# Row softmax of attention logits with a clipped relative-position bias

A Trainium2 kernel in Tile, and a series of changes to it. Each change is traced through the code, then its result is given.

Each of the 128 partitions owns 264 consecutive rows of one batch and head, and the rows are processed in groups of `R` through the buffers `L[0]` to `L[BUFS - 1]`. The vector engine first builds the strip `F`, a sliding table of the clipped bias, with its temporaries placed in the last `L`, and `made` holds back the load of that buffer until the strip is done. For each group the vector engine adds a window of `F`, the scalar engine takes the exponential in place with row sums in `tot[u]`, and the vector engine multiplies by the reciprocals. The sync engine stores the group and gpsimd reloads the buffer. Counting semaphores order all of it: `loaded[u]` is a rising count, while `added`, `summed`, `inverted`, `scaled` and `stored[u]` are taken back after each wait.

## The reference

~~~python
import numpy as np
def setup_inputs():
    B, H, S = (2, 8, 2112)
    max_rel = 16
    return {'logits': np.random.randn(B, H, S, S).astype(np.float32), 'rel_bias': np.random.randn(H, 2 * max_rel + 1).astype(np.float32)}
def reference(logits, rel_bias):
    B, H, S, _ = logits.shape
    max_rel = 16
    pos = np.arange(S)
    rel = pos[:, None] - pos[None, :]
    rel_clipped = np.clip(rel, -max_rel, max_rel) + max_rel
    bias = rel_bias[:, rel_clipped].copy()
    logits = logits + bias[None, :, :, :]
    logits = logits - logits.max(axis=-1, keepdims=True)
    exp = np.exp(logits)
    return (exp / exp.sum(axis=-1, keepdims=True)).astype(np.float32)
import numpy as _np_drawn
_drawn = setup_inputs
def setup_inputs():
    _np_drawn.random.seed(92544728)
    return _drawn()
~~~

## The kernel

This version passes the check below.

~~~python
from contextlib import ExitStack
import concourse.bass as bass
import concourse.tile as tile
from concourse import bass_utils, mybir
from concourse._compat import with_exitstack
FP32 = mybir.dt.float32
INT32 = mybir.dt.int32
EXP = mybir.ActivationFunctionType.Exp
ALU = mybir.AluOpType
@with_exitstack
def kernel_body(
    ctx: ExitStack,
    tc: tile.TileContext,
    logits: bass.AP,
    rel_bias: bass.AP,
    out: bass.AP,
):
    nc = tc.nc
    P = 128
    B, H, S, S2 = logits.shape
    assert S == S2
    MR = 16
    W = 2 * MR + 1
    Q = P // (B * H)
    T = S // Q
    assert Q * B * H == P and T * Q == S and T % W == 0
    M = T // W
    R = 4
    PARTS = [(0, 2), (2, R)]
    BUFS = 6
    N = T // R
    assert N * R == T and N % BUFS == 0 and R % 2 == 0
    FW = S + T - 1
    NB = (FW - 2 * MR) // W
    assert NB * W + 2 * MR == FW
    RS = R * S
    const = ctx.enter_context(tc.tile_pool(name="const", bufs=1))
    F = const.tile([P, FW], FP32, tag="F", name="F")
    rbP = const.tile([P, W], FP32, tag="rbP", name="rbP")
    one = const.tile([P, 1], FP32, tag="one", name="one")
    L = [const.tile([P, RS], FP32, tag=f"L{u}", name=f"L{u}") for u in range(BUFS)]
    tot = [const.tile([P, R], FP32, tag=f"tot{u}", name=f"tot{u}") for u in range(BUFS)]
    qi, mm, qm, eq, lt, gt, rest = (
        L[BUFS - 1][:, NB * m : NB * (m + 1)] for m in range(7)
    )
    qi = qi.bitcast(INT32)
    mm = mm.bitcast(INT32)
    def rows(t, start, run=RS):
        return bass.AP(
            tensor=t.tensor, offset=t.offset + start * S, ap=[[T * S, P], [1, run]]
        )
    section = ctx.enter_context(tc.tile_critical(name="rows"))
    loaded = [nc.alloc_semaphore(f"loaded{u}") for u in range(BUFS)]
    stored = [nc.alloc_semaphore(f"stored{u}") for u in range(BUFS)]
    table = nc.alloc_semaphore("table")
    blocks_ready = nc.alloc_semaphore("blocks_ready")
    strip = nc.alloc_semaphore("strip")
    first = nc.alloc_semaphore("first")
    made = nc.alloc_semaphore("made")
    added = nc.alloc_semaphore("added")
    summed = nc.alloc_semaphore("summed")
    inverted = nc.alloc_semaphore("inverted")
    scaled = nc.alloc_semaphore("scaled")
    def take(eng, sem, v):
        eng.wait_ge(sem, v).then_inc(sem, -v)
    def load(eng, u, start):
        eng.dma_start(out=L[u][:], in_=rows(logits, start)).then_inc(loaded[u], 16)
    def store(eng, u, start):
        take(eng, scaled, 1)
        eng.dma_start(out=rows(out, start), in_=L[u][:]).then_inc(stored[u], 16)
    def reload(eng, u, start):
        take(eng, stored[u], 16)
        load(eng, u, start)
    def add(eng, u, r0, r1, start):
        x = L[u]
        x3 = bass.AP(
            tensor=x.tensor,
            offset=x.offset + (r1 - 1) * S,
            ap=[[list(x.ap[0])[0], P], [-S, r1 - r0], [1, S]],
        )
        F3 = bass.AP(
            tensor=F.tensor,
            offset=(F.offset + T - r1) - start,
            ap=[[list(F.ap[0])[0], P], [1, r1 - r0], [1, S]],
        )
        eng.tensor_tensor(out=x3, in0=x3, in1=F3, op=ALU.add).then_inc(added, 1)
    def exps(eng, u):
        for r0, r1 in PARTS:
            take(eng, added, 1)
            for i in range(r0, r1):
                x = L[u][:, i * S : (i + 1) * S]
                e = eng.activation(out=x, in_=x, func=EXP, accum_out=tot[u][:, i : i + 1])
            e.then_inc(summed, 1)
    def vec(eng, u, start, loads):
        eng.wait_ge(loaded[u], loads)
        for r0, r1 in PARTS:
            add(eng, u, r0, r1, start)
        for r0, r1 in PARTS:
            take(eng, summed, 1)
            t = tot[u][:, r0:r1]
            eng.reciprocal(out=t, in_=t).then_inc(inverted, 1)
            take(eng, inverted, 1)
            for i in range(r0, r1):
                x = L[u][:, i * S : (i + 1) * S]
                e = eng.tensor_scalar_mul(out=x, in0=x, scalar1=tot[u][:, i : i + 1])
        e.then_inc(scaled, 1)
    def passes(eng, n0, body):
        with eng.Fori(0, ((N - n0) // BUFS - 1) * 8 + 1, 8) as i:
            for n in range(n0, n0 + BUFS):
                body(n % BUFS, i * (BUFS * R // 8) + n * R, i * 2 + 16 * (n // BUFS + 1))
    def strip_of(eng):
        assert M * Q & (M * Q - 1) == 0
        low = rbP[:, W - 1 : W]
        high = rbP[:, 0:1]
        pitch = list(F.ap[0])[0]
        blocks = bass.AP(tensor=F.tensor, offset=F.offset + MR, ap=[[pitch, P], [W, NB], [1, W]])
        rev = bass.AP(
            tensor=rbP.tensor,
            offset=rbP.offset + W - 1,
            ap=[[list(rbP.ap[0])[0], P], [0, NB], [-1, W]],
        )
        def wide(t):
            return bass.AP(
                tensor=t.tensor, offset=t.offset, ap=[[list(t.ap[0])[0], P], [1, NB], [0, W]]
            )
        def step(ins):
            ins.then_inc(strip, 1)
            take(eng, strip, 1)
        take(eng, blocks_ready, 2)
        step(eng.tensor_single_scalar(out=qi, in_=qi, scalar=M * Q - 1, op=ALU.bitwise_and))
        step(eng.tensor_tensor(out=qm, in0=qi, in1=mm, op=ALU.subtract))
        for m, op in ((eq, ALU.is_equal), (lt, ALU.is_gt), (gt, ALU.is_lt)):
            step(eng.tensor_scalar(out=m, in0=qm, scalar1=0.0, scalar2=None, op0=op))
        take(eng, table, 16 * B)
        step(eng.tensor_scalar(out=rest, in0=lt, scalar1=low, scalar2=None, op0=ALU.mult))
        step(eng.tensor_copy(out=F[:, 0:MR], in_=low.to_broadcast([P, MR])))
        step(
            eng.scalar_tensor_tensor(
                out=rest, in0=gt, scalar=high, in1=rest, op0=ALU.mult, op1=ALU.add
            )
        )
        step(eng.tensor_copy(out=F[:, FW - MR : FW], in_=high.to_broadcast([P, MR])))
        step(eng.tensor_tensor(out=blocks, in0=wide(eq), in1=rev, op=ALU.mult))
        step(eng.tensor_tensor(out=blocks, in0=blocks, in1=wide(rest), op=ALU.add))
        eng.sem_inc(made, 1)
    def table_load(eng, bs):
        for b in bs:
            eng.dma_start(
                out=rbP[b * H * Q : (b + 1) * H * Q],
                in_=bass.AP(
                    tensor=rel_bias.tensor,
                    offset=rel_bias.offset,
                    ap=[[W, H], [0, Q], [1, W]],
                ),
            ).then_inc(table, 16)
    def row_load(eng, r0, m, sem):
        x = L[0]
        eng.dma_start(
            out=bass.AP(
                tensor=x.tensor,
                offset=x.offset + r0 * S,
                ap=[[list(x.ap[0])[0], P], [2 * S, m], [1, S]],
            ),
            in_=bass.AP(
                tensor=logits.tensor,
                offset=logits.offset + r0 * S,
                ap=[[T * S, P], [2 * S, m], [1, S]],
            ),
        ).then_inc(sem, 16)
    def sync_part(eng):
        row_load(eng, 0, R // 2, first)
        row_load(eng, 1, R // 2 - 1, first)
        eng.wait_ge(loaded[BUFS - 2], 16)
        passes(eng, 0, lambda u, start, loads: store(eng, u, start))
        for n in range(BUFS):
            take(eng, stored[n], 16)
    def gpsimd_part(eng):
        row_load(eng, R - 1, 1, loaded[0])
        eng.iota(qi, pattern=[[0, NB]], base=0, channel_multiplier=M).then_inc(
            blocks_ready, 1
        )
        eng.iota(mm, pattern=[[1, NB]], base=1 - M, channel_multiplier=0).then_inc(
            blocks_ready, 1
        )
        for n in range(1, BUFS):
            if n == BUFS - 1:
                take(eng, made, 1)
            load(eng, n, n * R)
        passes(eng, BUFS, lambda u, start, loads: reload(eng, u, start))
    def scalar_part(eng):
        table_load(eng, range(B))
        eng.activation(
            out=one, in_=nc.const_aps.tensor(0.0, [P, 1], FP32), func=EXP
        )
        passes(eng, 0, lambda u, start, loads: exps(eng, u))
    def vector_part(eng):
        strip_of(eng)
        take(eng, first, 32)
        passes(eng, 0, lambda u, start, loads: vec(eng, u, start, loads))
    sync_part(nc.sync)
    gpsimd_part(nc.gpsimd)
    scalar_part(nc.scalar)
    vector_part(nc.vector)
_INS = ['logits', 'rel_bias']
_OUTS = [((2, 8, 2112, 2112), 'float32')]
def kernel(**inputs):
    import numpy as _np
    import concourse.bacc as _bacc
    import concourse.tile as _tile
    from concourse import mybir as _mybir
    from concourse.bass_utils import run_bass_kernel_spmd as _run
    nc = _bacc.Bacc("TRN2", target_bir_lowering=False, num_devices=1)
    arrays, args = {}, []
    for name in _INS:
        a = _np.ascontiguousarray(inputs[name])
        if a.dtype.kind in "iu":
            a = a.astype(_np.int64)
        arrays[f"in_{name}_dram"] = a
        args.append(nc.dram_tensor(f"in_{name}_dram", a.shape, _mybir.dt.from_np(a.dtype), kind="ExternalInput").ap())
    for i, (shape, dtype) in enumerate(_OUTS):
        dt = _mybir.dt.from_np(_np.dtype(dtype))
        args.append(nc.dram_tensor(f"out_{i}_dram", shape, dt, kind="ExternalOutput").ap())
    with _tile.TileContext(nc) as tc:
        kernel_body(tc, *args)
    r = _run(nc, [arrays], core_ids=[0])
    got = tuple(r.results[0][f"out_{i}_dram"] for i in range(len(_OUTS)))
    return got[0]
~~~

## The check

Each version is built for the chip and then run in the instruction-level simulator with its race detector on. The run must end, and the outputs must be finite and agree with the reference within bounds. A version can fail by a data race (a PSUM bank conflict among them), a semaphore race, a deadlock, NaN or inf, wrong values, a read of memory that it has not written, or a refusal by the build. The simulator fills memory that was never written with NaN and refuses most reads of bytes that still belong to an earlier tile. Tile gives a tile its slot at its first write; tiles of one tag take their slots in the order in which the code first writes them, while other ready work may be reordered; a deadlock over slots is found when the kernel is built.

## Change 1, to the kernel above

~~~diff
--- before.py
+++ after.py
@@ -25,9 +25,9 @@
     T = S // Q
     assert Q * B * H == P and T * Q == S and T % W == 0
     M = T // W
-    R = 4
-    PARTS = [(0, 2), (2, R)]
-    BUFS = 6
+    R = 6
+    PARTS = [(0, 2), (2, 4), (4, R)]
+    BUFS = 4
     N = T // R
     assert N * R == T and N % BUFS == 0 and R % 2 == 0
     FW = S + T - 1
~~~

The change sets `R` to 6 with three entries in `PARTS` and reduces `BUFS` to 4. Two things are to be checked: whether the three `row_load` calls cover all six rows of `L[0]` with `first` reaching exactly 32, and whether `BUFS * R // 8` and `N % BUFS` keep `passes` visiting each group once.

`row_load` steps its rows by `2 * S`. With `R` = 6, `row_load(eng, 0, R // 2, first)` writes rows 0, 2 and 4, `row_load(eng, 1, R // 2 - 1, first)` writes rows 1 and 3, and gpsimd's `row_load(eng, R - 1, 1, loaded[0])` writes row 5. The two DMAs on `first` raise it by 16 each, so it reaches exactly the 32 that the vector engine takes. `vec` then waits for `loaded[0]` at 16, so all six rows have landed before `add`.

`N` is 264 / 6 = 44, and 44 % 4 is 0. `BUFS * R // 8` is 24 // 8 = 3 without remainder, so trip k with i = 8k starts at 24k + 6n for n from 0 to 3. Eleven trips give groups 0 to 43, ending at rows 258 to 263. gpsimd's ten trips with n from 4 to 7 reload groups 4 to 43.

Each group raises `added` and `summed` three times, once per entry of `PARTS`, and both consumers loop over the same `PARTS`. Four buffers of 50,688 bytes take 202,752 bytes per partition.

Verdict: it passes the check.

Result: the version passed the check.

## Change 2, on top of change 1

This one passes the check and is taken as given; later changes start from it.

~~~diff
--- before.py
+++ after.py
@@ -167,40 +167,41 @@
                 ap=[[T * S, P], [2 * S, m], [1, S]],
             ),
         ).then_inc(sem, 16)
-    def sync_part(eng):
-        row_load(eng, 0, R // 2, first)
-        row_load(eng, 1, R // 2 - 1, first)
-        eng.wait_ge(loaded[BUFS - 2], 16)
-        passes(eng, 0, lambda u, start, loads: store(eng, u, start))
-        for n in range(BUFS):
-            take(eng, stored[n], 16)
-    def gpsimd_part(eng):
-        row_load(eng, R - 1, 1, loaded[0])
-        eng.iota(qi, pattern=[[0, NB]], base=0, channel_multiplier=M).then_inc(
-            blocks_ready, 1
-        )
-        eng.iota(mm, pattern=[[1, NB]], base=1 - M, channel_multiplier=0).then_inc(
-            blocks_ready, 1
-        )
-        for n in range(1, BUFS):
-            if n == BUFS - 1:
-                take(eng, made, 1)
-            load(eng, n, n * R)
-        passes(eng, BUFS, lambda u, start, loads: reload(eng, u, start))
-    def scalar_part(eng):
-        table_load(eng, range(B))
-        eng.activation(
-            out=one, in_=nc.const_aps.tensor(0.0, [P, 1], FP32), func=EXP
-        )
-        passes(eng, 0, lambda u, start, loads: exps(eng, u))
-    def vector_part(eng):
-        strip_of(eng)
-        take(eng, first, 32)
-        passes(eng, 0, lambda u, start, loads: vec(eng, u, start, loads))
-    sync_part(nc.sync)
-    gpsimd_part(nc.gpsimd)
-    scalar_part(nc.scalar)
-    vector_part(nc.vector)
+    with nc.Block() as block:
+        @block.sync
+        def _(eng):
+            row_load(eng, 0, R // 2, first)
+            row_load(eng, 1, R // 2 - 1, first)
+            eng.wait_ge(loaded[BUFS - 2], 16)
+            passes(eng, 0, lambda u, start, loads: store(eng, u, start))
+            for n in range(BUFS):
+                take(eng, stored[n], 16)
+        @block.gpsimd
+        def _(eng):
+            row_load(eng, R - 1, 1, loaded[0])
+            eng.iota(qi, pattern=[[0, NB]], base=0, channel_multiplier=M).then_inc(
+                blocks_ready, 1
+            )
+            eng.iota(mm, pattern=[[1, NB]], base=1 - M, channel_multiplier=0).then_inc(
+                blocks_ready, 1
+            )
+            for n in range(1, BUFS):
+                if n == BUFS - 1:
+                    take(eng, made, 1)
+                load(eng, n, n * R)
+            passes(eng, BUFS, lambda u, start, loads: reload(eng, u, start))
+        @block.scalar
+        def _(eng):
+            table_load(eng, range(B))
+            eng.activation(
+                out=one, in_=nc.const_aps.tensor(0.0, [P, 1], FP32), func=EXP
+            )
+            passes(eng, 0, lambda u, start, loads: exps(eng, u))
+        @block.vector
+        def _(eng):
+            strip_of(eng)
+            take(eng, first, 32)
+            passes(eng, 0, lambda u, start, loads: vec(eng, u, start, loads))
 _INS = ['logits', 'rel_bias']
 _OUTS = [((2, 8, 2112, 2112), 'float32')]
 def kernel(**inputs):
~~~

## Change 3, on top of change 2

~~~diff
--- before.py
+++ after.py
@@ -25,11 +25,11 @@
     T = S // Q
     assert Q * B * H == P and T * Q == S and T % W == 0
     M = T // W
-    R = 6
-    PARTS = [(0, 2), (2, 4), (4, R)]
-    BUFS = 4
+    R = 4
+    PARTS = [(0, 2), (2, R)]
+    BUFS = 6
     N = T // R
-    assert N * R == T and N % BUFS == 0 and R % 2 == 0
+    assert N * R == T and N % BUFS == 0
     FW = S + T - 1
     NB = (FW - 2 * MR) // W
     assert NB * W + 2 * MR == FW
@@ -37,7 +37,6 @@
     const = ctx.enter_context(tc.tile_pool(name="const", bufs=1))
     F = const.tile([P, FW], FP32, tag="F", name="F")
     rbP = const.tile([P, W], FP32, tag="rbP", name="rbP")
-    one = const.tile([P, 1], FP32, tag="one", name="one")
     L = [const.tile([P, RS], FP32, tag=f"L{u}", name=f"L{u}") for u in range(BUFS)]
     tot = [const.tile([P, R], FP32, tag=f"tot{u}", name=f"tot{u}") for u in range(BUFS)]
     qi, mm, qm, eq, lt, gt, rest = (
@@ -56,6 +55,7 @@
     blocks_ready = nc.alloc_semaphore("blocks_ready")
     strip = nc.alloc_semaphore("strip")
     first = nc.alloc_semaphore("first")
+    half = nc.alloc_semaphore("half")
     made = nc.alloc_semaphore("made")
     added = nc.alloc_semaphore("added")
     summed = nc.alloc_semaphore("summed")
@@ -170,15 +170,24 @@
     with nc.Block() as block:
         @block.sync
         def _(eng):
-            row_load(eng, 0, R // 2, first)
-            row_load(eng, 1, R // 2 - 1, first)
+            row_load(eng, 0, 2, first)
+            if R > 3:
+                row_load(eng, 1, (R - 2) // 2, first)
             eng.wait_ge(loaded[BUFS - 2], 16)
-            passes(eng, 0, lambda u, start, loads: store(eng, u, start))
+            store(eng, 0, 0)
+            take(eng, scaled, 1)
+            for r0, r1, sem in ((0, R // 2, half), (R // 2, R, stored[1])):
+                eng.dma_start(
+                    out=rows(out, R + r0, (r1 - r0) * S), in_=L[1][:, r0 * S : r1 * S]
+                ).then_inc(sem, 16)
+            for n in range(2, BUFS):
+                store(eng, n, n * R)
+            passes(eng, BUFS, lambda u, start, loads: store(eng, u, start))
             for n in range(BUFS):
                 take(eng, stored[n], 16)
         @block.gpsimd
         def _(eng):
-            row_load(eng, R - 1, 1, loaded[0])
+            row_load(eng, R - 1 if R > 3 else 1, 1, loaded[0])
             eng.iota(qi, pattern=[[0, NB]], base=0, channel_multiplier=M).then_inc(
                 blocks_ready, 1
             )
@@ -189,18 +198,19 @@
                 if n == BUFS - 1:
                     take(eng, made, 1)
                 load(eng, n, n * R)
+            take(eng, half, 16)
             passes(eng, BUFS, lambda u, start, loads: reload(eng, u, start))
         @block.scalar
         def _(eng):
             table_load(eng, range(B))
             eng.activation(
-                out=one, in_=nc.const_aps.tensor(0.0, [P, 1], FP32), func=EXP
+                out=tot[0][:, 0:1], in_=nc.const_aps.tensor(0.0, [P, 1], FP32), func=EXP
             )
             passes(eng, 0, lambda u, start, loads: exps(eng, u))
         @block.vector
         def _(eng):
             strip_of(eng)
-            take(eng, first, 32)
+            take(eng, first, 16 * (R - 2))
             passes(eng, 0, lambda u, start, loads: vec(eng, u, start, loads))
 _INS = ['logits', 'rel_bias']
 _OUTS = [((2, 8, 2112, 2112), 'float32')]
~~~

The change sets `R = 4`, splits the first store of `L[1]` over `half` and `stored[1]`, and replaces `one` with a column of `tot[0]`. Two things are to be checked: whether both halves of `L[1]` are stored before its reload, and whether the warm-up write to `tot[0]` is ordered before the accumulator output and its reader.

After the second take on `scaled`, sync issues two DMAs from `L[1]`: columns 0 to 4224 raise `half` by 16 and columns 4224 to 8448 raise `stored[1]` by 16. gpsimd runs `take(eng, half, 16)` before `passes`, and its `reload` of `L[1]` takes 16 from `stored[1]`. Both halves have left the buffer before the new load is issued.

The warm-up activation writes `tot[0][:, 0:1]` and carries no `then_inc`. The scalar engine's next activation is `exps` with `u` = 0 and `i` = 0, whose `accum_out=tot[u][:, i : i + 1]` is the same column. The one wait between them is `take(eng, added, 1)`. `added` is raised by the vector engine's `add`, which rests on `blocks_ready`, `table`, `first` and `loaded[0]`, and none of these follows the warm-up. The second write of the column has no wait that covers the first, a data race met before `reciprocal` reads.

The Trainium skill's page "ScalarE: Activation LUTs" gives back-to-back ACTIVATEs an overlap of about 93 ns, against 1759 ns to stream 2112 elements before the sum exists. By these figures the sum should land last on a chip; the check's rule is what breaks.

Verdict: it fails with a data race.

Result: the version failed with a data race.

~~~text
RaceCondition: Single-core race (core 0)
WRITE(tot0_66) without proper synchronization with prior op WRITE(tot0_66) which is Activation instruction #3, but this WRITE is only synchronized with Activation instructions through #0.
Prior Instruction I-153 : ACT Activation out=[dt.float32@tot0_66_set:[[4, 128], [1, 1]]] in=[dt.float32@const-float32-0.0_set:[[1, 128], [1, 1]], 0, 1, 0] func=ActivationFunctionType.Exp 
Current Instruction I-160 : ACT Activation out=[dt.float32@L0_60_set:[[8448, 128], [1, 2112]], dt.float32@tot0_66_set:[[4, 128], [1, 1]]] in=[dt.float32@L0_60_set:[[8448, 128], [1, 2112]], 0, 1, 0] func=ActivationFunctionType.Exp 
~~~

## Change 4, on top of change 2

~~~diff
--- before.py
+++ after.py
@@ -200,7 +200,7 @@
         @block.vector
         def _(eng):
             strip_of(eng)
-            take(eng, first, 32)
+            take(eng, first, 16 * (R - 2))
             passes(eng, 0, lambda u, start, loads: vec(eng, u, start, loads))
 _INS = ['logits', 'rel_bias']
 _OUTS = [((2, 8, 2112, 2112), 'float32')]
~~~

The change makes the vector engine take `16 * (R - 2)` from `first` in place of 32. Two things are to be checked: whether the `row_load` calls that signal `first` post that amount at the `R` in force, and whether the waits on `first` and `loaded[0]` together cover every row of `L[0]` before `add` reads it.

`R` is 6 in the version it starts from. Sync calls `row_load(eng, 0, R // 2, first)` with three rows and `row_load(eng, 1, R // 2 - 1, first)` with two. Each is one DMA with `.then_inc(sem, 16)`, whatever its row count, so `first` ends at 32. The new take asks for 16 * (6 - 2) = 64, and no other line raises `first`.

The rows themselves are complete: 0, 2, 4 and 1, 3 under `first`, 5 under `loaded[0]`. The count alone decides.

The vector engine finishes `strip_of`, raises `made`, and stops at `first` with 32 against 64, before its first `add`. `added` therefore stays 0, and the scalar engine stops at its first take in `exps`. `scaled` is raised only at the end of `vec`, so sync passes `loaded[2]` and stops in `store` with `scaled` at 0 against 1. With no store issued, `stored[0]` stays 0, and gpsimd, having loaded `L[1]` to `L[3]`, stops in `reload` needing 16. All of them wait on the vector engine, whose own count cannot rise: a deadlock.

Verdict: it deadlocks.

Result: the version deadlocked.

~~~text
DeadlockException: Deadlock detected!
simulate(): machine quiescent with 5 timeline(s) still parked — deadlock:
  The program has branches, so an instruction said to be still to come may never run.
  Core 0: DVE is stuck at I-195 (EventSemaphore, just after kernel.py:144): first (Sem111) is 32 and must be >= 64. Everything found on this core that adds to it has run; SP I-75 (DMACopy, kernel.py:158) is the last in program order.
  Core 0: PE is stuck at I-290 (EventSemaphore): barrier_Pool_Activation_PE_DVE_SP_release (Sem97) is 0 and must be >= 1. PL I-297 (EventSemaphore) would add 4, but comes 17 instructions after I-110, where PL is stuck; 2 more instructions would add to it.
[cut]
~~~

## Change 5, on top of change 2

~~~diff
--- before.py
+++ after.py
@@ -25,11 +25,11 @@
     T = S // Q
     assert Q * B * H == P and T * Q == S and T % W == 0
     M = T // W
-    R = 6
-    PARTS = [(0, 2), (2, 4), (4, R)]
-    BUFS = 4
+    R = 3
+    PARTS = [(0, 2), (2, R)]
+    BUFS = 8
     N = T // R
-    assert N * R == T and N % BUFS == 0 and R % 2 == 0
+    assert N * R == T and N % BUFS == 0
     FW = S + T - 1
     NB = (FW - 2 * MR) // W
     assert NB * W + 2 * MR == FW
@@ -56,6 +56,7 @@
     blocks_ready = nc.alloc_semaphore("blocks_ready")
     strip = nc.alloc_semaphore("strip")
     first = nc.alloc_semaphore("first")
+    half = nc.alloc_semaphore("half")
     made = nc.alloc_semaphore("made")
     added = nc.alloc_semaphore("added")
     summed = nc.alloc_semaphore("summed")
@@ -170,15 +171,24 @@
     with nc.Block() as block:
         @block.sync
         def _(eng):
-            row_load(eng, 0, R // 2, first)
-            row_load(eng, 1, R // 2 - 1, first)
+            row_load(eng, 0, 2, first)
+            if R > 3:
+                row_load(eng, 1, (R - 2) // 2, first)
             eng.wait_ge(loaded[BUFS - 2], 16)
-            passes(eng, 0, lambda u, start, loads: store(eng, u, start))
+            store(eng, 0, 0)
+            take(eng, scaled, 1)
+            for r0, r1, sem in ((0, R // 2, half), (R // 2, R, stored[1])):
+                eng.dma_start(
+                    out=rows(out, R + r0, (r1 - r0) * S), in_=L[1][:, r0 * S : r1 * S]
+                ).then_inc(sem, 16)
+            for n in range(2, BUFS):
+                store(eng, n, n * R)
+            passes(eng, BUFS, lambda u, start, loads: store(eng, u, start))
             for n in range(BUFS):
                 take(eng, stored[n], 16)
         @block.gpsimd
         def _(eng):
-            row_load(eng, R - 1, 1, loaded[0])
+            row_load(eng, R - 1 if R > 3 else 1, 1, loaded[0])
             eng.iota(qi, pattern=[[0, NB]], base=0, channel_multiplier=M).then_inc(
                 blocks_ready, 1
             )
@@ -189,6 +199,7 @@
                 if n == BUFS - 1:
                     take(eng, made, 1)
                 load(eng, n, n * R)
+            take(eng, half, 16)
             passes(eng, BUFS, lambda u, start, loads: reload(eng, u, start))
         @block.scalar
         def _(eng):
@@ -200,7 +211,7 @@
         @block.vector
         def _(eng):
             strip_of(eng)
-            take(eng, first, 32)
+            take(eng, first, 16 * (R - 2))
             passes(eng, 0, lambda u, start, loads: vec(eng, u, start, loads))
 _INS = ['logits', 'rel_bias']
 _OUTS = [((2, 8, 2112, 2112), 'float32')]
~~~

The change sets `R = 3` and `BUFS = 8`, reshapes the first-row loads, and splits the first store of `L[1]` over `half` and `stored[1]`. Two things are to be checked: whether the tiles of `const`, with eight `L`, eight `tot` and `one`, fit in SBUF, and whether the `row_load` calls and `first` cover all three rows of `L[0]`.

Eight `L` tiles of 3 * 2112 fp32 take 8 * 25,344 = 202,752 bytes per partition. `F` adds 9,500 bytes, `rbP` 132, `one` 4 and the eight `tot` 96. With every tile rounded up to 32 bytes the sum is 212,704. The Trainium skill's page "SBUF — State Buffer" leaves about 208 KiB, 212,992 bytes, beside the descriptor scratch, so the pool fits.

`row_load(eng, 0, 2, first)` steps by `2 * S` and writes rows 0 and 2. `R > 3` is false, so sync issues no second load, and gpsimd's `R - 1 if R > 3 else 1` gives row 1 under `loaded[0]`. `first` gets 16 and the vector engine takes 16 * (3 - 2) = 16.

`L[1]` leaves as row 0 under `half` and rows 1 and 2 under `stored[1]`. gpsimd takes `half` before any reload and `stored[1]` in that buffer's `reload`. The peeled stores cover groups 0 to 7, and ten trips at 24k + 3n with n from 8 to 15 cover groups 8 to 87.

Verdict: it passes the check.

Result: the version passed the check.

## Change 6, on top of change 2

~~~diff
--- before.py
+++ after.py
@@ -170,8 +170,9 @@
     with nc.Block() as block:
         @block.sync
         def _(eng):
-            row_load(eng, 0, R // 2, first)
-            row_load(eng, 1, R // 2 - 1, first)
+            row_load(eng, 0, 2, first)
+            if R > 3:
+                row_load(eng, 1, (R - 2) // 2, first)
             eng.wait_ge(loaded[BUFS - 2], 16)
             passes(eng, 0, lambda u, start, loads: store(eng, u, start))
             for n in range(BUFS):
~~~

The change rewrites the sync engine's first loads as a `row_load` of two rows and, when `R > 3`, one of `(R - 2) // 2` rows. Two things are to be checked: whether these and the gpsimd `row_load` write every row of `L[0]` that `add` reads, and whether `first` reaches the 32 that the vector engine takes.

`R` is 6 in the version it starts from, and `row_load` steps by `2 * S`. `row_load(eng, 0, 2, first)` writes rows 0 and 2. `R > 3` holds, so `row_load(eng, 1, (R - 2) // 2, first)` runs with m = 2 and writes rows 1 and 3. gpsimd's `row_load(eng, R - 1, 1, loaded[0])` writes row 5. Row 4, columns 8448 to 10,559 of `L[0]`, is written by none of the three, and the strip's temporaries lie in `L[3]`, not here.

`first` gets 16 from each of the two sync DMAs, 32 in all, and the vector engine takes 32. `loaded[0]` reaches 16 from row 5. Every wait is satisfied, so nothing holds the vector engine back.

`vec` then issues one `add` per entry of `PARTS`. The pairs (0, 2) and (2, 4) read rows 0 to 3, which have landed. The third pair, (4, 6), reads rows 4 and 5 as `in0=x3`; row 5 is there and row 4 is not. That `add` reads memory that is partly unwritten on the first group.

Verdict: it reads memory that it has not written, or goes out of bounds.

Result: the version read memory that it had not written, or went out of bounds.

~~~text
RuntimeError: Attempt to read data for sbuf tensor L0_61 (id: 9) accessed memory that's partially uninitialized
~~~

## Change 7, on top of change 2

~~~diff
--- before.py
+++ after.py
@@ -25,11 +25,11 @@
     T = S // Q
     assert Q * B * H == P and T * Q == S and T % W == 0
     M = T // W
-    R = 6
-    PARTS = [(0, 2), (2, 4), (4, R)]
-    BUFS = 4
+    R = 4
+    PARTS = [(0, 2), (2, R)]
+    BUFS = 6
     N = T // R
-    assert N * R == T and N % BUFS == 0 and R % 2 == 0
+    assert N * R == T and N % BUFS == 0
     FW = S + T - 1
     NB = (FW - 2 * MR) // W
     assert NB * W + 2 * MR == FW
@@ -56,6 +56,7 @@
     blocks_ready = nc.alloc_semaphore("blocks_ready")
     strip = nc.alloc_semaphore("strip")
     first = nc.alloc_semaphore("first")
+    half = nc.alloc_semaphore("half")
     made = nc.alloc_semaphore("made")
     added = nc.alloc_semaphore("added")
     summed = nc.alloc_semaphore("summed")
@@ -170,15 +171,24 @@
     with nc.Block() as block:
         @block.sync
         def _(eng):
-            row_load(eng, 0, R // 2, first)
-            row_load(eng, 1, R // 2 - 1, first)
+            row_load(eng, 0, 2, first)
+            if R > 3:
+                row_load(eng, 1, (R - 2) // 2, first)
             eng.wait_ge(loaded[BUFS - 2], 16)
-            passes(eng, 0, lambda u, start, loads: store(eng, u, start))
+            store(eng, 0, 0)
+            take(eng, scaled, 1)
+            for r0, r1, sem in ((0, R // 2, half), (R // 2, R, stored[1])):
+                eng.dma_start(
+                    out=rows(out, R + r0, (r1 - r0) * S), in_=L[1][:, r0 * S : r1 * S]
+                ).then_inc(sem, 16)
+            for n in range(2, BUFS):
+                store(eng, n, n * R)
+            passes(eng, BUFS, lambda u, start, loads: store(eng, u, start))
             for n in range(BUFS):
                 take(eng, stored[n], 16)
         @block.gpsimd
         def _(eng):
-            row_load(eng, R - 1, 1, loaded[0])
+            row_load(eng, R - 1 if R > 3 else 1, 1, loaded[0])
             eng.iota(qi, pattern=[[0, NB]], base=0, channel_multiplier=M).then_inc(
                 blocks_ready, 1
             )
@@ -189,6 +199,7 @@
                 if n == BUFS - 1:
                     take(eng, made, 1)
                 load(eng, n, n * R)
+            take(eng, half, 16)
             passes(eng, BUFS, lambda u, start, loads: reload(eng, u, start))
         @block.scalar
         def _(eng):
@@ -200,7 +211,7 @@
         @block.vector
         def _(eng):
             strip_of(eng)
-            take(eng, first, 32)
+            take(eng, first, 16 * (R - 2))
             passes(eng, 0, lambda u, start, loads: vec(eng, u, start, loads))
 _INS = ['logits', 'rel_bias']
 _OUTS = [((2, 8, 2112, 2112), 'float32')]
~~~

The change sets `R = 4` and `BUFS = 6`, rewrites the first-row loads, and splits the first store of `L[1]` over `half` and `stored[1]`. Two things are to be checked: whether `L[1]` is reloaded only after both halves are stored, and whether the peeled stores and `passes` from `BUFS` write every group of `out` once.

After taking its second `scaled`, sync issues two DMAs from `L[1]`. Rows 0 and 1 go to `rows(out, 4, 4224)` and raise `half` by 16; rows 2 and 3 go to `rows(out, 6, 4224)` and raise `stored[1]` by 16. gpsimd takes 16 from `half` before it enters `passes`, and the `reload` of `L[1]` takes 16 from `stored[1]` before `load`. Both parts of the buffer are in `out` before it is overwritten.

`N` is 66. `store(eng, 0, 0)` writes group 0, the split pair group 1, and the loop over n from 2 to 5 the next four. `passes(eng, BUFS, ...)` makes (66 - 6) / 6 = 10 trips at 24k + 4n with n from 6 to 11, which is groups 6 to 65. That consumes 66 of `scaled`, one per `vec`. `stored[1]` is raised eleven times, against ten reloads and one closing take.

The first rows hold too: 0 and 2, then 1, raise `first` to 32 = 16 * (4 - 2), and row 3 comes under `loaded[0]`. The warm-up writes `one`, which nothing else touches.

Verdict: it passes the check.

Result: the version passed the check.

## Change 8, on top of change 2

~~~diff
--- before.py
+++ after.py
@@ -25,11 +25,11 @@
     T = S // Q
     assert Q * B * H == P and T * Q == S and T % W == 0
     M = T // W
-    R = 6
-    PARTS = [(0, 2), (2, 4), (4, R)]
-    BUFS = 4
+    R = 3
+    PARTS = [(0, 2), (2, R)]
+    BUFS = 8
     N = T // R
-    assert N * R == T and N % BUFS == 0 and R % 2 == 0
+    assert N * R == T and N % BUFS == 0
     FW = S + T - 1
     NB = (FW - 2 * MR) // W
     assert NB * W + 2 * MR == FW
@@ -37,7 +37,6 @@
     const = ctx.enter_context(tc.tile_pool(name="const", bufs=1))
     F = const.tile([P, FW], FP32, tag="F", name="F")
     rbP = const.tile([P, W], FP32, tag="rbP", name="rbP")
-    one = const.tile([P, 1], FP32, tag="one", name="one")
     L = [const.tile([P, RS], FP32, tag=f"L{u}", name=f"L{u}") for u in range(BUFS)]
     tot = [const.tile([P, R], FP32, tag=f"tot{u}", name=f"tot{u}") for u in range(BUFS)]
     qi, mm, qm, eq, lt, gt, rest = (
@@ -56,6 +55,7 @@
     blocks_ready = nc.alloc_semaphore("blocks_ready")
     strip = nc.alloc_semaphore("strip")
     first = nc.alloc_semaphore("first")
+    half = nc.alloc_semaphore("half")
     made = nc.alloc_semaphore("made")
     added = nc.alloc_semaphore("added")
     summed = nc.alloc_semaphore("summed")
@@ -170,15 +170,24 @@
     with nc.Block() as block:
         @block.sync
         def _(eng):
-            row_load(eng, 0, R // 2, first)
-            row_load(eng, 1, R // 2 - 1, first)
+            row_load(eng, 0, 2, first)
+            if R > 3:
+                row_load(eng, 1, (R - 2) // 2, first)
             eng.wait_ge(loaded[BUFS - 2], 16)
-            passes(eng, 0, lambda u, start, loads: store(eng, u, start))
+            store(eng, 0, 0)
+            take(eng, scaled, 1)
+            for r0, r1, sem in ((0, R // 2, half), (R // 2, R, stored[1])):
+                eng.dma_start(
+                    out=rows(out, R + r0, (r1 - r0) * S), in_=L[1][:, r0 * S : r1 * S]
+                ).then_inc(sem, 16)
+            for n in range(2, BUFS):
+                store(eng, n, n * R)
+            passes(eng, BUFS, lambda u, start, loads: store(eng, u, start))
             for n in range(BUFS):
                 take(eng, stored[n], 16)
         @block.gpsimd
         def _(eng):
-            row_load(eng, R - 1, 1, loaded[0])
+            row_load(eng, R - 1 if R > 3 else 1, 1, loaded[0])
             eng.iota(qi, pattern=[[0, NB]], base=0, channel_multiplier=M).then_inc(
                 blocks_ready, 1
             )
@@ -189,18 +198,19 @@
                 if n == BUFS - 1:
                     take(eng, made, 1)
                 load(eng, n, n * R)
+            take(eng, half, 16)
             passes(eng, BUFS, lambda u, start, loads: reload(eng, u, start))
         @block.scalar
         def _(eng):
             table_load(eng, range(B))
             eng.activation(
-                out=one, in_=nc.const_aps.tensor(0.0, [P, 1], FP32), func=EXP
+                out=tot[0][:, 0:1], in_=nc.const_aps.tensor(0.0, [P, 1], FP32), func=EXP
             )
             passes(eng, 0, lambda u, start, loads: exps(eng, u))
         @block.vector
         def _(eng):
             strip_of(eng)
-            take(eng, first, 32)
+            take(eng, first, 16 * (R - 2))
             passes(eng, 0, lambda u, start, loads: vec(eng, u, start, loads))
 _INS = ['logits', 'rel_bias']
 _OUTS = [((2, 8, 2112, 2112), 'float32')]
~~~

The change sets `R = 3` and `BUFS = 8`, removes `one` in favour of a column of `tot[0]`, and splits the first store of `L[1]`. Two things are to be checked: whether the tiles of `const` fit in SBUF, and whether the takes on `half` and `stored[1]` cover both parts of `L[1]` before its reload.

Eight `L` tiles of 25,344 bytes make 202,752 per partition, and `F`, `rbP` and the eight `tot` add 9,500, 132 and 96. Rounded up to 32 bytes per tile the sum is 212,672, under the usable amount of about 212,800.

`R // 2` is 1, so row 0 of `L[1]` leaves under `half` and rows 1 and 2 under `stored[1]`, 16 each. gpsimd takes `half` ahead of `passes` and `stored[1]` inside the `reload` of `L[1]`. The buffer is empty before it is filled again.

What decides is the warm-up, which writes `tot[0][:, 0:1]` and signals nothing. The next activation, in `exps` with `u` = 0 and `i` = 0, writes the same column as `accum_out`. Its only wait, `take(eng, added, 1)`, follows the vector engine's `add`, whose inputs come from gpsimd, the DMAs and the strip, never from the warm-up. The write-write pair is a data race. The Trainium skill's page "ScalarE: Activation LUTs" puts the overlap of adjacent ACTIVATEs near 93 ns, far below the 1759 ns of a 2112-element row, so by these figures the sum should land last, and it is the check's rule that is broken.

Verdict: it fails with a data race.

Result: the version failed with a data race.

~~~text
RaceCondition: Single-core race (core 0)
WRITE(tot0_68) without proper synchronization with prior op WRITE(tot0_68) which is Activation instruction #3, but this WRITE is only synchronized with Activation instructions through #0.
Prior Instruction I-172 : ACT Activation out=[dt.float32@tot0_68_set:[[3, 128], [1, 1]]] in=[dt.float32@const-float32-0.0_set:[[1, 128], [1, 1]], 0, 1, 0] func=ActivationFunctionType.Exp 
Current Instruction I-179 : ACT Activation out=[dt.float32@L0_60_set:[[6336, 128], [1, 2112]], dt.float32@tot0_68_set:[[3, 128], [1, 1]]] in=[dt.float32@L0_60_set:[[6336, 128], [1, 2112]], 0, 1, 0] func=ActivationFunctionType.Exp 
~~~
